# A change to a kernel

A Trainium2 kernel in raw Bass. Each change is traced through the code before it is run; then its result is given, and at the end why.

## The inputs

From the reference program:

~~~python
D_MODEL = 1024
BATCH = 1
SEQ = 256
DEPTH = 1
RET_WIDTH = D_MODEL
RET_HEADS = 8
RET_HEAD_DIM = RET_WIDTH // RET_HEADS
RET_CHUNK = 128
ROPE_BASE = 10000.0
LRU_WIDTH = D_MODEL
LRU_BLOCKS = 8
LRU_BLOCK_DIM = LRU_WIDTH // LRU_BLOCKS
LRU_C = 8.0
CONV_WIDTH = 4
MIX_WIDTH = RET_WIDTH + LRU_WIDTH
IN_SPLITS = (RET_WIDTH, 2 * RET_WIDTH, 3 * RET_WIDTH, 4 * RET_WIDTH, 4 * RET_WIDTH + LRU_WIDTH)
IN_WIDTH = 4 * RET_WIDTH + 2 * LRU_WIDTH
NORM_EPS = 1e-6
DEPTH_2 = 2
CTX_LEN = 256
GRID_W = 64
N_BRANCH = 3
BRANCH_W = D_MODEL // 2
HEAD_DIM = 64
ML_HEADS = 4
ML_HEAD_DIM = BRANCH_W // ML_HEADS
ML_CHUNK = 64
GQA_HEADS = BRANCH_W // HEAD_DIM
GQA_KV_HEADS = 2
GQA_GROUP = GQA_HEADS // GQA_KV_HEADS
NA_HEADS = BRANCH_W // HEAD_DIM
NA_WIN_R = 8
NA_WIN_C = 16
Q_BLOCK = 128
ROPE_THETA = 10000.0
FFN_DIM = ((8 * D_MODEL // 3 + 127) // 128) * 128
CONV_K = 3
EPS = 1e-6
IN_SPLITS_2 = tuple(sum(IN_SIZES[:i + 1]) for i in range(len(IN_SIZES) - 1))
def setup_inputs(seed=0):
    out = dict(first_inputs(seed))
    for name, value in second_inputs(seed + 1).items():
        if name != "x":
            out[name + "_2"] = value
    return out
def setup_inputs(seed=0):
    import zlib
    import numpy as np
    out = dict(_drawn_inputs(seed))
    spreads = {}
    factors = {'conv_b': 2.829,
     'gate_a_b': 34.225,
     'gate_x_b': 23.445,
     'g_post_ffn_2': 2.762,
     'g_ml_out_2': 3.097,
     'g_q_2': 8.0,
     'g_k_2': 8.0,
     'na_rpb_2': 25.557,
     'conv_b_2': 5.458}
    for name, (base, spread) in spreads.items():
        noise = np.random.default_rng([zlib.crc32(name.encode()), seed]).standard_normal(out[name].shape)
        drawn = base * np.exp(spread * noise) if base else spread * noise
        out[name] = jnp.asarray(drawn.astype(out[name].dtype))
    for name, factor in factors.items():
        out[name] = (out[name] * factor).astype(out[name].dtype)
    return out
~~~

## The kernel

This version passes the check below. Parts that the changes do not touch are left out, as marked.

~~~python
from contextlib import ExitStack
import numpy as np
import concourse.bass as bass
from concourse import mybir
F32 = mybir.dt.float32
F32R = mybir.dt.float32r
ACT = mybir.ActivationFunctionType
ALU = mybir.AluOpType
AX = mybir.AxisListType
P = 128
D = 1024
KD = D // P
T = 256
NT = T // P
TT = 2 * T
COLS = 512
KP = 2
RING = 4
# ... lines 19 to 25 stand in the diff
MH = 4
AH = 8
HD = 64
BW = 512
FF = 2816
FB = FF // P
# ... lines 32 to 66 left out
def stream():
    out = chunk("w_in", 0, 0, 12)
    for first, end in ((KD, 2 * KD), (0, KD // 2), (KD // 2, KD)):
        for c in range(2):
            out += [("w_out", 0, c, k) for k in range(first, end, KP)]
    for l in range(LAYERS):
        out += chunk("w_in_2", l, 0, 9)
        for b in range(3):
            for half in range(2):
                out += chunk("w_in_2", l, 9 + 2 * b + half, 10 + 2 * b + half)
                out += chunk("w_branch", l, 2 * b + half, 2 * b + half + 1, BW // P)
        out += chunk("w_out_2", l, 0, 2)
        out += chunk("w_up", l, 0, FB // 2)
        out += chunk("w_down", l, 0, 2, FB)
    return out
NPIECES = len(stream())
FIRST_MERGE = stream().index(("w_in_2", 0, 9, 0))
LAST_OUT = stream().index(("w_out", 0, 0, KD // 2))
FIRST_UP = stream().index(("w_up", 0, 0, 0))
def mod_after():
    at = [3, 3, 8, 10, 12, 15, 20, 21, 23, 26, 28, 36, 37, 41, 42, 46]
    for half in range(6):
        first = FIRST_MERGE + 6 * half
        at += [first + 4 + i for i in range(4)] if half < 4 else [first + 3 + i // 2 for i in range(8)]
    for n in range(4 * (FB // 2)):
        at += [FIRST_UP + 3 + n] * (1 + (n >= 28 and n % 4 == 0))
    return at
def build(nc, wst, mods_in, c_in, x_in, ctx_in, vec_in, tab_in, rot_in, decay_in, gatew_in, rowg_in, gout_in, bias_in, out, plan,
          planning):
    es = ExitStack()
    base = (nc.sbuf_base + 31) // 32 * 32
    KB = 1024
    def sb(name, shape, at, dt=F32):
# ... lines 100 to 103 left out
    w_raw = sb("w_raw", [P, RING, KP * COLS], 48 * KB)
    w_hi = sb("w_hi", [P, RING, KP, COLS], 64 * KB, F32R)
    w_lo = sb("w_lo", [P, RING, KP, COLS], 80 * KB, F32R)
    R = 96 * KB
# ... lines 108 to 130 left out
    S = R
# ... lines 132 to 134 left out
    aq = sb("aq", [P, 2 * NT, BW], S)
# ... lines 136 to 145 left out
    gkT = sb("gkT", [P, 2, TT], R + 64.0625 * KB)
# ... lines 147 to 157 left out
    at = [C]
# ... lines 159 to 182 left out
    junk_mix = sb("junk_mix", [P, 4, COLS], R + 48.0625 * KB)
    junk_ffn = sb("junk_ffn", [P, 4, COLS], 32 * KB)
# ... lines 185 to 191 left out
    bank = [es.enter_context(nc.psum_tensor(f"bank{b}", [P, 512], F32)) for b in range(8)]
    bank_filled = [es.enter_context(nc.semaphore(f"bank_filled{b}")) for b in range(8)]
# ... lines 194 to 200 stand in the diff
    rot_loaded = es.enter_context(nc.semaphore("rot_loaded"))
    gatew_loaded = es.enter_context(nc.semaphore("gatew_loaded"))
    decay_loaded = es.enter_context(nc.semaphore("decay_loaded"))
    rowg_loaded = es.enter_context(nc.semaphore("rowg_loaded"))
    x_loaded = [es.enter_context(nc.semaphore(f"x_loaded{t}")) for t in range(NT)]
    ctx_loaded = es.enter_context(nc.semaphore("ctx_loaded"))
    gout_loaded = es.enter_context(nc.semaphore("gout_loaded"))
    bias_loaded = [es.enter_context(nc.semaphore(f"bias_loaded{s}")) for s in range(4)]
    out_stored = es.enter_context(nc.semaphore("out_stored"))
    c_loaded = es.enter_context(nc.semaphore("c_loaded"))
    mod_loaded = [es.enter_context(nc.semaphore(f"mod_loaded{s}")) for s in range(MOD_SLOTS)]
    mod_used = es.enter_context(nc.semaphore("mod_used"))
    class Counter:
        def __init__(self, name):
            self.name, self.sem, self.n = name, es.enter_context(nc.semaphore(name)), 0
# ... lines 216 to 302 left out
    pieces = [0]
    def take(pe, key, pool="rot"):
# ... lines 305 to 311 left out
    def filled(key):
# ... lines 313 to 337 left out
    class Steps:
# ... lines 339 to 353 left out
        def mark(self, counter, key):
            plan[(counter.name, key)] = self.at
    A, W = Steps("act_chain"), Steps("dve_chain")
    with nc.Block() as block:
        @block.sync
        def _(sp):
            sp.dma_start(tab[:], tab_in).then_inc(tab_loaded, 16)
            sp.dma_start(vec[:], vec_in).then_inc(vec_loaded, 16)
            after = mod_after()
            m = 0
# ... lines 364 to 370 stand in the diff
                    sp.dma_start(c_rows[:], c_in).then_inc(c_loaded, 16)
                if p == 2 * RING - 1:
                    sp.dma_start(gatew[:], gatew_in).then_inc(gatew_loaded, 16)
                if p == 4 * RING - 1:
                    sp.dma_start(decay[:], decay_in).then_inc(decay_loaded, 16)
                    sp.dma_start(rowg[:], rowg_in).then_inc(rowg_loaded, 16)
                while m < len(after) and after[m] <= p:
                    if m >= MOD_SLOTS:
                        sp.wait_ge(mod_used, m - MOD_SLOTS + 1)
                    sp.dma_start(mod_w[:, m % MOD_SLOTS, :], mods_in[m]).then_inc(mod_loaded[m % MOD_SLOTS], 16)
                    m += 1
        @block.gpsimd
        def _(pool):
            def split_lo(i, s, first):
# ... lines 385 to 396 stand in the diff
                for s in range(RING):
                    split_lo(i, s, False)
        @block.tensor
        def _(pe):
            def gemm(banks, tiles, x_hi, x_lo, weights_stationary, beside=None, inputs=None,
# ... lines 402 to 404 left out
                n = tiles // KP
                at = pieces[0]
                order = [([p], banks) for p in range(n - RING if by_bank else n)]
                if by_bank:
                    order += [(range(n - RING, n), [bank_]) for bank_ in banks]
                for some, of in order:
                    for p in some:
                        s = (at + p) % RING
# ... lines 413 to 419 stand in the diff
                            if key not in held:
                                held[key] = take(pe, key, pool) if opens else psum(key)
                            for i, (oc, wc, xcols) in enumerate(subs):
                                for kk in range(KP):
                                    k = p * KP + kk
                                    for t, (w, x) in enumerate(((w_hi, x_hi), (w_hi, x_lo), (w_lo, x_hi))):
# ... lines 426 to 430 left out
                            if key == banks[-1][0]:
# ... lines 432 to 434 left out
                            elif p == n - 1 and closes:
                                mm.then_inc(*filled(key))
# ... lines 437 to 447 left out
            def gemm_tok(key, tts, x_hi, x_lo, tiles=KD, cols=COLS, at=0, **more):
                per = 512 // cols
                banks = []
# ... lines 451 to 457 left out
            for g in range(KD // 2):
# ... lines 459 to 463 left out
                mm.then_inc(*filled(("xT", g)))
            xs = slice(0, T)
            def gate(n):
# ... lines 467 to 471 left out
                mm.then_inc(*filled(("gate", n)))
            def ret_scores(h):
# ... lines 474 to 478 left out
                mm.then_inc(*filled(("rs", h)))
            def ret_out(h):
# ... lines 481 to 486 left out
                mm.then_inc(*filled(("ro", h)))
            def ret_turn(h):
# ... lines 489 to 492 left out
                mm.then_inc(*filled(("ry", h)))
# ... lines 494 to 523 left out
            def out_last():
                at = pieces[0]
                for t in range(NT):
                    for c in range(2):
                        key = (("out", c), t)
                        for p in range(2):
                            n = at + 2 * c + p
# ... lines 531 to 537 stand in the diff
                                for i, (w, x) in enumerate(((w_hi, mix_hi), (w_hi, mix_lo), (w_lo, mix_hi))):
                                    mm = pe.matmul(psum(key)[:], x[:, k, t * P:(t + 1) * P], w[:, n % RING, kk, :],
# ... lines 540 to 542 left out
                        if t == NT - 1:
                            plan[("filled", key)] = ("piece", 0, at + 2 * (c + 1), at + 2 * (c + 1))
                        else:
                            mm.then_inc(*filled(key))
                            b, count = plan[("filled", key)][1:3]
                            plan[("filled", key)] = ("bank", b, count, at + 1)
# ... lines 549 to 567 left out
            for c in range(2):
                gemm_tok(("out", c), [0, 1], mix_hi, mix_lo, tiles=4, opens=False, closes=False,
                         inputs=None if c else lambda p: drained_at(("ry", KP * p + KP - 1)))
            out_last()
            def norm_T(l, which, tts):
                for t in tts:
                    pe.wait_ge(*xn_ready.at((l, which, t)))
                for k in range(KD):
# ... lines 576 to 578 left out
                    mm.then_inc(*filled(("nT", l, which, k)))
            def normed(l, which):
                return lambda p: hT_ready.at((l, which, KP * p + KP - 1))
            def spread(l, which, sets):
                pe.wait_ge(*gcol_ready.at((l, which)))
                for s in sets:
                    for half in range(2):
# ... lines 586 to 590 left out
                        mm.then_inc(*filled(("spread", l, which, s, half)))
            for l in range(LAYERS):
                last = l == LAYERS - 1
                every = slice(0, TT)
                tts = list(range(4))
                q_tts = [2, 3] if last else tts
# ... lines 597 to 599 left out
                def turn_heads():
                    for t in q_tts:
                        pe.wait_ge(*aq_ready.at((l, t)))
                    for j in range(4):
# ... lines 604 to 606 left out
                        mm.then_inc(*filled(("gqT", l, j)))
                    for t in tts:
                        pe.wait_ge(*ak_ready.at((l, t)))
                    for j in range(2):
# ... lines 611 to 613 left out
                        mm.then_inc(*filled(("gkT", l, j)))
                def attention(kind, q_, k_, v_, prob):
                    pe.wait_ge(*drained_at((("nv", l), 3) if kind == "na" else ("gkT", l, 1)))
# ... lines 617 to 619 left out
                    def a_scores(u):
# ... lines 621 to 626 left out
                        mm.then_inc(*filled((kind, "s", l, h, t)))
                    def a_turn(u):
# ... lines 629 to 633 left out
                        mm.then_inc(*filled((kind, "t", l, h, t)))
                    def a_out(u):
# ... lines 636 to 646 left out
                        if h % 2 == 1 and t == q_tts[-1]:
                            mm.then_inc(*filled((kind, "o", l, h // 2)))
# ... lines 649 to 659 left out
                banks = [((("kv", l), g), [(slice(j * T, (j + 1) * T), slice(0, T),
                                           slice((2 * g + j) * P, (2 * g + j + 1) * P)) for j in range(2)])
                         for g in range(2)]
                outs = [(key, take(pe, key), subs, False) for key, subs in banks]
                gkey = ("gates", l)
                outs.append((gkey, take(pe, gkey), [(every, slice(T, T + P), every)], True))
# ... lines 666 to 672 stand in the diff
                        for n, (oc, wc, xcols) in enumerate(subs):
                            for kk in range(KP):
                                k = p * KP + kk
                                for t, (w, x) in enumerate(((w_hi, hT_hi), (w_hi, hT_lo), (w_lo, hT_hi))):
# ... lines 677 to 680 left out
                        if p == KD // KP - 1 and key != gkey:
                            mm.then_inc(*filled(key))
                    mm.then_inc(piece_used, 1)
                    if p == KD // KP - 1:
# ... lines 685 to 704 left out
                mm.then_inc(*filled(("acol", l)))
                pe.wait_ge(*drained_at((("mv", l), 3)))
                pe.wait_ge(*drained_at(("acol", l)))
                def ml_rows(h):
                    for d in range(2):
# ... lines 710 to 714 left out
                        mm.then_inc(*filled(("mb", l, h, d)))
                def ml_scores(h, s):
# ... lines 717 to 719 left out
                    mm.then_inc(*filled(("ms", l, h, s)))
                def ml_out(h, d):
                    pe.wait_ge(*ml_w_ready.at((l, h)))
                    for g in range(len(q_tts) // 2):
# ... lines 724 to 730 left out
                        mm.then_inc(*filled(("mh", l, h, d, g)))
# ... lines 732 to 755 left out
                        gemm_T(("br", l, b, half), qs, yT_hi, yT_lo, tiles=BW // P, beside=beside)
                def turn_mlstm():
                    pe.wait_ge(*ml_y.at(l))
                    for h in range(MH):
# ... lines 760 to 762 left out
                        mm.then_inc(*filled(("my", l, h)))
# ... lines 764 to 783 left out
        def _(act):
            a = nc.scalar
            def split_hi(upto):
                while hi_done[0] < min(upto, NPIECES):
                    p = hi_done[0]
                    act.wait_ge(raw_loaded[p % RING], 16 * (p // RING + 1))
                    if p >= RING:
                        act.wait_ge(piece_used, p - RING + 1)
                    a.activation(w_hi[:, p % RING].rearrange("p k n -> p (k n)"), w_raw[:, p % RING, :],
                                 ACT.Copy).then_inc(hi_ready, 1)
                    hi_done[0] += 1
            def ahead(key):
                split_hi(plan.get(("filled", key), (0, 0, 0, 0))[3] + RING - 1)
# ... lines 797 to 846 left out
            def tok(c, dst, func):
                half = slice(0, COLS) if c < 6 else slice(COLS, D)
                for g in range(2):
# ... lines 850 to 852 left out
                    a.activation(dst[:, g, half], psum(key)[:], func).then_inc(*A.drain(key))
# ... lines 854 to 857 left out
            def ret_mix(h):
                ahead(("ry", h))
                act.wait_ge(*filled_at(("ry", h)))
                a.activation(mix_hi[:, h, :], psum(("ry", h))[:, 0:T], ACT.Copy).then_inc(*A.tell(ret_hi, h))
# ... lines 862 to 934 left out
            def output(l, which, w, tts, o, junk, gains, nxt):
                for c in range(2):
                    for g, t in enumerate(tts):
# ... lines 938 to 940 left out
                        if c == 0:
                            if which == "mix" and g == 0:
                                act.wait_ge(*merged_ready.at((l, KD - 1)))
                            a.activation(o[:, t, 0:COLS], psum(key)[:], ACT.Copy).then_inc(*A.next())
# ... lines 945 to 956 left out
                    if c == 0:
                        if which == "ffn":
                            act.wait_ge(*fT_ready.at((l, FB // 2 - 1)))
# ... lines 960 to 967 left out
            for l in range(LAYERS):
                last = l == LAYERS - 1
                tts = list(range(4))
                q_tts = [2, 3] if last else tts
                t0 = q_tts[0] * P
                nq = TT - t0
# ... lines 974 to 1069 left out
                for g, t in enumerate(q_tts):
# ... lines 1071 to 1073 left out
                    a.activation(aq[:, t, :], psum(key)[:], ACT.Copy).then_inc(*A.drain(key))
# ... lines 1075 to 1084 left out
                for j in range(2):
# ... lines 1086 to 1088 left out
                    a.activation(gkT[:, j, :], psum(key)[:], ACT.Copy).then_inc(*A.drain(key))
# ... lines 1090 to 1097 left out
                a.activation(zo[:, q_tts[0]:, :], zo[:, q_tts[0]:, :], ACT.Sigmoid).then_inc(*A.tell(zo_ready, l))
# ... lines 1099 to 1128 left out
                def merge(b, beside=None):
                    per = 512 // nq
                    for half in range(2):
                        def gate(g, key):
# ... lines 1133 to 1143 left out
                        if half == 1 and b < 2:
# ... lines 1145 to 1147 left out
                            act.wait_ge(*filled_at((("br", l, b, 1), 4 // per - 1)))
# ... lines 1149 to 1163 left out
                for c in range(FB // 2 + lag):
                    if c < FB // 2:
                        for g in range(4 // per):
# ... lines 1167 to 1171 left out
                            for j in range(per):
                                q = g * per + j
                                blk = 2 * c + q % 2 + (FB if q >= 2 else 0)
                                a.activation(conv[:, q, conv_cols(c)], psum(key)[:, j * nq:(j + 1) * nq], ACT.Identity,
                                             scale=V(f"ffn_w{l}", 2 * FB + blk), bias=V(f"ffn_b{l}", blk))\
# ... lines 1177 to 1185 left out
                output(l, "ffn", "down", q_tts, o_ffn, junk_ffn, gain_ffn, None if last else (l + 1, "mix"))
            act.wait_ge(out_stored, 32)
# ... lines 1188 to 1193 stand in the diff
            dve.wait_ge(*root_ready.at("b1"))
# ... lines 1195 to 1199 left out
            for g in range(KD // 2):
                dve.wait_ge(*xT_hi_ready.at(g))
                v.tensor_tensor(xT_lo[:, 2 * g:2 * g + 2, :], xt_tmp[:, 2 * g:2 * g + 2, :],
                                xT_hi[:, 2 * g:2 * g + 2, :].bitcast(F32), ALU.subtract).then_inc(*W.tell(xT_ready, g))
# ... lines 1204 to 1206 left out
            v.tensor_tensor(lam[:, 2, :], lam[:, 2, :], lam[:, 3, :], ALU.add).then_inc(*W.next())
# ... lines 1208 to 1217 stand in the diff
                    for s in range(sets):
# ... lines 1219 to 1225 left out
            def mod_ops(n):
                for _ in range(n):
                    next(mods, None)
            def mod_bias(l, j0, j1, sets, done):
                dve.wait_ge(mod_used, done)
# ... lines 1231 to 1236 stand in the diff
                for half in (slice(0, HD), slice(HD, P)):
                    src = slice(HD, P) if half.start == 0 else slice(0, HD)
                    v.tensor_tensor(rot_tmp[half, :, :], ps[src, :, :], rot[src, 1, :].unsqueeze(1).to_broadcast([HD, 2, T]), ALU.mult)\
# ... lines 1240 to 1242 left out
                dve.wait_ge(*W.last())
# ... lines 1244 to 1249 stand in the diff
                for j in range(1, 4):
                    dve.wait_ge(*W.last())
                    v.scalar_tensor_tensor(xc[:, n, :], xlT[:, n, j:j + T], V("conv_w", 8 * j + n), xc[:, n, :],
# ... lines 1253 to 1266 stand in the diff
                    v.bn_stats(bnst[:, t, 0:6], ps[:, t * P:(t + 1) * P]).then_inc(*W.next())
# ... lines 1268 to 1271 left out
            def ret_norm(h):
# ... lines 1273 to 1277 left out
                dve.wait_ge(*ret_root.at(h))
# ... lines 1279 to 1284 stand in the diff
                                    bnst[:, 2 + h % 2, 2 + t:3 + t], ALU.subtract, ALU.mult)\
                        .then_inc(*(W.drain(key) if t == NT - 1 else W.next()))
            def ret_gate(h):
                dve.wait_ge(*W.last())
# ... lines 1289 to 1294 stand in the diff
            def rotated(c, dst, ready, i):
# ... lines 1296 to 1304 stand in the diff
                dve.wait_ge(*lru_hi.at(n))
                v.tensor_tensor(mix_lo[:, HEADS + n, :], xc[:, n, :], mix_hi[:, HEADS + n, :].bitcast(F32), ALU.subtract)\
                    .then_inc(*W.tell(lru_y, n))
            dve.wait_ge(*c_ready.at(0))
            mod_ops(4)
            for n in range(4):
                conv_block(n)
            mod_ops(2)
            for n in range(4, HEADS):
                conv_block(n)
            mod_ops(2)
# ... lines 1316 to 1325 left out
            mod_ops(2)
# ... lines 1327 to 1335 left out
            mod_ops(2)
# ... lines 1337 to 1342 stand in the diff
            ret_norm(1)
# ... lines 1344 to 1361 left out
            mod_ops(4)
            rotated(8, qT, q_ready, 2)
            mod_ops(4)
            rotated(9, kT, k_ready, 2)
            mod_ops(2)
            ret_decay(4)
            mod_ops(2)
            ret_decay(5)
            ret_norm(4)
# ... lines 1371 to 1376 stand in the diff
            ret_decay(7)
# ... lines 1378 to 1385 left out
            mod_ops(2)
            mod_bias(0, 0, 16, 2, 16)
# ... lines 1388 to 1393 stand in the diff
                W.mark(h1_ready, t)
# ... lines 1395 to 1423 left out
            def norm(l, which, tts):
                o = 0 if which == "mix" else 3
# ... lines 1426 to 1431 stand in the diff
                    parts = [(1, T, TT)] if t0 else [(0, 0, T), (1, T, TT)]
# ... lines 1433 to 1440 left out
            def norm_lo(l, which, k, t0):
                dve.wait_ge(*hT_hi_ready.at((l, which, k)))
# ... lines 1443 to 1457 stand in the diff
                    v.tensor_tensor(o[:, t, COLS:D], psum(key)[:], gains[:, t // 2, COLS:D], ALU.mult).then_inc(*W.drain(key))
# ... lines 1459 to 1467 left out
            for l in range(LAYERS):
                last = l == LAYERS - 1
                tts = list(range(4))
                q_tts = [2, 3] if last else tts
                t0 = q_tts[0] * P
                nq = TT - t0
# ... lines 1474 to 1476 left out
                if l == 0:
                    norm_gains(0, "mix")
                    for t in tts:
                        norm_tile(0, "mix", t)
                norm(l, "mix", tts)
                sq = gprob[:, 0, :]
# ... lines 1483 to 1488 stand in the diff
                    dve.wait_ge(*W.last())
# ... lines 1490 to 1539 left out
                def attention(kind, prob):
                    units = [(h, t) for h in range(AH) for t in q_tts]
# ... lines 1542 to 1546 left out
                    def maxes(u):
                        h, t = units[u]
# ... lines 1549 to 1554 stand in the diff
                                load_bias(h)
                                dve.wait_ge(*W.last())
# ... lines 1557 to 1589 left out
                def gate_rows():
# ... lines 1591 to 1608 left out
                    v.tensor_tensor(rows[0:G, 0, :], rows[0:G, 0, :], rows[0:G, 3, :], ALU.subtract).then_inc(*W.next())
# ... lines 1610 to 1621 left out
                    v.scalar_tensor_tensor(rows[0:G, 3, :], rows[0:G, 3, :], -1.0, rows[0:G, 4, :], ALU.mult, ALU.subtract)\
# ... lines 1623 to 1627 left out
                for _ in attention("ga", gprob):
                    next(rows_steps, None)
# ... lines 1630 to 1646 stand in the diff
                    for u0, u1 in ml_ranges(d, s, t0 // P):
                        if u0 <= s * P < u1:
# ... lines 1649 to 1657 left out
                        ins.then_inc(*(W.drain(key) if fin and s == 3 else W.next()))
                    W.mark(ml_e, (l, h, d, s))
# ... lines 1660 to 1665 stand in the diff
                            dve.wait_ge(*ml_exp.at((l, h, d, s)))
                            w_ = ml_w[:, d, s, u0:u1]
                            v.tensor_tensor(w_, psum(key)[:, u0:u1], w_, ALU.mult)\
                                .then_inc(*(W.drain(key) if n == len(parts) - 1 else W.next()))
                    W.mark(ml_w_ready, (l, h))
# ... lines 1671 to 1676 stand in the diff
                        v.tensor_copy(rs[:, 48:50], ps[:, :, P]).then_inc(*W.next())
# ... lines 1678 to 1721 left out
                for t in q_tts:
# ... lines 1723 to 1725 left out
                                               ALU.mult, ALU.mult).then_inc(*W.next())
# ... lines 1727 to 1732 stand in the diff
                W.mark(yT_ready, (l, 0))
                def merge(b, beside=None):
                    per = 512 // nq
                    banks = 4 // per
                    for half in range(2):
                        for n in range(KD // KP * banks):
                            if beside:
                                beside.slot()
                            if l == 0 and (b == 2 or n % 2):
                                mod_ops(1)
                        for p in range(BW // P // KP):
                            for g in range(banks):
                                if p == BW // P // KP - 1:
                                    branch(b, half, g, per)
                                if beside:
                                    beside.slot()
                        if b == 2:
                            W.mark(merged_sum, (l, half))
# ... lines 1751 to 1756 stand in the diff
                                            ALU.subtract).then_inc(*W.next())
# ... lines 1758 to 1764 stand in the diff
                    m = merged[:, 4 * half + g * per:4 * half + (g + 1) * per, t0:TT]
                    if b == 0:
                        v.tensor_tensor(m, ps, gate, ALU.mult).then_inc(*W.drain(key))
                        W.mark(gate_used, (l, b, half, g))
                    else:
                        v.tensor_tensor(gate, ps, gate, ALU.mult).then_inc(*W.drain(key))
                        dve.wait_ge(*W.last())
                        v.tensor_tensor(m, m, gate, ALU.add).then_inc(*W.tell(gate_used, (l, b, half, g)))
                na = Beside(attention("na", nprob), NA_EVERY, NA_SKIP if last else 2 * NA_SKIP)
                merge(0, na)
# ... lines 1775 to 1780 stand in the diff
                if l == 0:
                    mod_bias(0, 16, 48, 2, 48)
                    post_gains(0, "mix")
                post(l, "mix", "wo", q_tts, o_mix, gain_mix, (l, "ffn"))
                norm(l, "ffn", q_tts)
                per = 512 // nq
# ... lines 1787 to 1792 stand in the diff
                        for tap in (0, 2):
                            if tap == 2:
                                dve.wait_ge(*W.last())
                            for j in range(per):
                                q = g * per + j
                                blk = 2 * c + q % 2 + (FB if q >= 2 else 0)
                                ps = psum(key)[:, j * nq:(j + 1) * nq].rearrange("p (s t) -> p s t", t=T)
                                cv = conv[:, q, conv_cols(c)].rearrange("p (s t) -> p s t", t=T)
                                src, dst = (ps[:, :, 0:T - 1], cv[:, :, 1:T]) if tap == 0 else (ps[:, :, 1:T], cv[:, :, 0:T - 1])
                                v.scalar_tensor_tensor(dst, src, V(f"ffn_w{l}", tap * 2 * FB + blk), dst, ALU.mult, ALU.add)\
# ... lines 1803 to 1805 left out
                    if done >= 0:
# ... lines 1807 to 1810 left out
                        v.tensor_tensor(fT_lo[:, 2 * done:2 * done + 2, t0:TT], a_,
                                        fT_hi[:, 2 * done:2 * done + 2, t0:TT].bitcast(F32), ALU.subtract)\
                            .then_inc(*W.tell(fT_ready, (l, done)))
                if not last:
                    mod_ops(2 * MOD_BLOCKS)
                    mod_bias(1, 0, BOTH_MODS, 2, 96)
                    mod_bias(1, BOTH_MODS, MOD_BLOCKS, 1, 96)
                post(l, "ffn", "down", q_tts, o_ffn, gain_ffn, None if last else (l + 1, "mix"))
    es.close()
def pieces_of(w, cols):
    w = np.asarray(w)
    cols = np.asarray(cols)
    block = np.where(cols >= 0, w[:, np.maximum(cols, 0)], np.zeros((), w.dtype))
    return block.reshape(-1, KP, P, COLS).transpose(0, 2, 1, 3).reshape(-1, P, KP * COLS)
def chunk_columns(name, c):
    r = np.arange
    if name == "w_in":
        first = [8, 9, 0, 2, 4, 6, 10, 11, 1, 3, 5, 7][c]
        return r(first * COLS, (first + 1) * COLS)
    if name == "w_in_2":
        mq, mk, mv, mo, mg = 0, BW, 2 * BW, 3 * BW, 4 * BW
        aq = mg + 16
        ak, av = aq + BW, aq + BW + P
        nq = av + P
        zg = nq + 3 * BW
# ... lines 1836 to 1883 left out
def shape_tables():
# ... lines 1885 to 1893 left out
    half = HD // 2
# ... lines 1895 to 1919 left out
def kernel(**inputs):
# ... lines 1921 to 1951 left out
    plan = {}
# ... lines 1953 to 1957 left out
~~~

## The check

Each version is built for the chip and then run in the instruction-level simulator with its race detector on. The run must end, and the outputs must be finite and agree with the reference within bounds. A version can fail by a data race, a semaphore race, a deadlock, NaN or inf, wrong values, a read of memory that it has not written, or a refusal by the build. The simulator fills memory that was never written with NaN and refuses most reads of bytes that still belong to an earlier tile.

## Change 1, to the kernel above

~~~diff
--- before.py
+++ after.py
@@ -19,7 +19,6 @@
 RET_EVERY, RET_SKIP, GA_EVERY, ML_EVERY, NA_EVERY, NA_SKIP = 4, 2, 1, 1, 2, 8
 MOD_BLOCKS = 6 * D // P
 MOD_SLOTS = 2
-LO_PARTS = 4
 BOTH_MODS = 2 * KD
 EPS = 1e-6
 HEADS = 8
@@ -194,7 +193,8 @@
     bank_drained = [es.enter_context(nc.semaphore(f"bank_drained{b}")) for b in range(8)]
     raw_loaded = [es.enter_context(nc.semaphore(f"raw_loaded{s}")) for s in range(RING)]
     hi_ready = es.enter_context(nc.semaphore("hi_ready"))
-    lo_ready = es.enter_context(nc.semaphore("lo_ready"))
+    lo0_ready = es.enter_context(nc.semaphore("lo0_ready"))
+    lo1_ready = es.enter_context(nc.semaphore("lo1_ready"))
     piece_used = es.enter_context(nc.semaphore("piece_used"))
     tab_loaded = es.enter_context(nc.semaphore("tab_loaded"))
     vec_loaded = es.enter_context(nc.semaphore("vec_loaded"))
@@ -364,7 +364,8 @@
             for p in range(NPIECES):
                 s = p % RING
                 if p >= RING:
-                    sp.wait_ge(lo_ready, LO_PARTS * (p - RING + 1))
+                    sp.wait_ge(lo0_ready, p - RING + 1)
+                    sp.wait_ge(lo1_ready, p - RING + 1)
                 sp.dma_start(w_raw[:, s, :], wst[p]).then_inc(raw_loaded[s], 16)
                 if p == RING - 1:
                     sp.dma_start(rot[:], rot_in).then_inc(rot_loaded, 16)
@@ -385,12 +386,8 @@
                 pool.wait_ge(hi_ready, i * RING + s + 1)
                 if not first:
                     pool.wait_ge(piece_used, (i - 1) * RING + s + 1)
-                for q in range(LO_PARTS):
-                    n = KP * COLS // LO_PARTS
-                    part = slice(q * n, (q + 1) * n)
-                    nc.gpsimd.tensor_tensor(w_lo[:, s].rearrange("p k n -> p (k n)")[:, part], w_raw[:, s, part],
-                                            w_hi[:, s].rearrange("p k n -> p (k n)")[:, part].bitcast(F32),
-                                            ALU.subtract).then_inc(lo_ready, 1)
+                nc.gpsimd.tensor_tensor(w_lo[:, s, 0, :], w_raw[:, s, 0:COLS], w_hi[:, s, 0, :].bitcast(F32),
+                                        ALU.subtract).then_inc(lo0_ready, 1)
             for s in range(RING):
                 split_lo(0, s, True)
             with pool.Fori(1, NPIECES // RING) as i:
@@ -413,7 +410,8 @@
                         pieces[0] = at + p + 1
                         if of[0][0] == banks[0][0]:
                             pe.wait_ge(hi_ready, at + p + 1)
-                            pe.wait_ge(lo_ready, LO_PARTS * (at + p + 1))
+                            pe.wait_ge(lo0_ready, at + p + 1)
+                            pe.wait_ge(lo1_ready, at + p + 1)
                             if inputs is not None:
                                 pe.wait_ge(*inputs(p))
                         for key, subs in of:
@@ -531,7 +529,8 @@
                             pieces[0] = max(pieces[0], n + 1)
                             if t == 0:
                                 pe.wait_ge(hi_ready, n + 1)
-                                pe.wait_ge(lo_ready, LO_PARTS * (n + 1))
+                                pe.wait_ge(lo0_ready, n + 1)
+                                pe.wait_ge(lo1_ready, n + 1)
                                 pe.wait_ge(*drained_at(("ry", 5 + KP * p)))
                             for kk in range(KP):
                                 k = 4 + KP * p + kk
@@ -666,7 +665,8 @@
                 for p in range(KD // KP):
                     s = pieces[0] % RING
                     pe.wait_ge(hi_ready, pieces[0] + 1)
-                    pe.wait_ge(lo_ready, LO_PARTS * (pieces[0] + 1))
+                    pe.wait_ge(lo0_ready, pieces[0] + 1)
+                    pe.wait_ge(lo1_ready, pieces[0] + 1)
                     pieces[0] += 1
                     pe.wait_ge(*normed(l, "mix")(p))
                     for key, ps, subs, stationary in outs:
@@ -1188,6 +1188,16 @@
         @block.vector
         def _(dve):
             v = nc.vector
+            lo_done = [0]
+            def split_lo(upto):
+                while lo_done[0] < min(upto, NPIECES):
+                    p = lo_done[0]
+                    dve.wait_ge(hi_ready, p + 1)
+                    v.tensor_tensor(w_lo[:, p % RING, 1, :], w_raw[:, p % RING, COLS:KP * COLS],
+                                    w_hi[:, p % RING, 1, :].bitcast(F32), ALU.subtract).then_inc(lo1_ready, 1)
+                    lo_done[0] += 1
+            def ahead(key):
+                split_lo(plan.get(("filled", key), (0, 0, 0, 0))[3] + RING - 1)
             v.memset(zero[:], 0.0).then_inc(*W.next())
             v.memset(eps[:], EPS).then_inc(*W.tell(eps_ready, 0))
             v.memset(xlT[:, :, 0:3], 0.0).then_inc(*W.next())
@@ -1208,10 +1218,12 @@
             dve.wait_ge(*W.last())
             v.tensor_scalar(lam[:, 0, :], lam[:, 2, :], -8.0, None, ALU.mult).then_inc(*W.next())
             v.tensor_scalar(lam[:, 1, :], lam[:, 2, :], -16.0, None, ALU.mult).then_inc(*W.tell(lam_scaled, 0))
+            after = mod_after()
             def modulations():
                 for m in range(LAYERS * MOD_BLOCKS):
                     l, j = divmod(m, MOD_BLOCKS)
                     sets = 2 if l == 0 or j < BOTH_MODS else 1
+                    split_lo(after[m] - 1)
                     dve.wait_ge(mod_loaded[m % MOD_SLOTS], 16 * (m // MOD_SLOTS + 1))
                     if m:
                         dve.wait_ge(mod_used, m)
@@ -1231,6 +1243,7 @@
                 b = V(f"b_mod{l}", j0, j1 - j0).unsqueeze(2).to_broadcast([P, j1 - j0, sets])
                 v.tensor_tensor(modT[:, l, j0:j1, 0:sets], modT[:, l, j0:j1, 0:sets], b, ALU.add).then_inc(*W.next())
             def rotate(key, dst, b, rotated, tk):
+                ahead(key)
                 dve.wait_ge(*filled_at(key))
                 dve.wait_ge(rot_loaded, 16)
                 ps = psum(key)[:].rearrange("p (b t) -> p b t", b=2)
@@ -1244,6 +1257,7 @@
                 v.tensor_tensor(dst[:, b:b + 2, :], dst[:, b:b + 2, :], rot_tmp[:], ALU.add).then_inc(*W.tell(rotated, tk))
                 dve.wait_ge(*W.last())
             def conv_block(n):
+                ahead((("in", n // 4), n % 4 // 2))
                 dve.wait_ge(*drained_at((("in", n // 4), n % 4 // 2)))
                 v.tensor_scalar(xc[:, n, :], xlT[:, n, 0:T], V("conv_w", n), V("conv_b", n), ALU.mult, ALU.add)\
                     .then_inc(*W.next())
@@ -1253,14 +1267,17 @@
                                            ALU.mult, ALU.add).then_inc(*(W.tell(conv_ready, n) if j == 3 else W.next()))
             def ret_decay(h):
                 key = ("rs", h)
+                ahead(key)
                 dve.wait_ge(*filled_at(key))
                 ps = psum(key)
                 if h >= 2:
+                    ahead(("ro", h - 2))
                     dve.wait_ge(*filled_at(("ro", h - 2)))
                 v.tensor_tensor(sT[:, h % 2, 0:T], ps[:, 0:T], decay[:, h, :], ALU.mult).then_inc(*W.next())
                 v.tensor_tensor(sT[:, h % 2, T:T + P], ps[:, T:T + P], decay[:, h, 0:P], ALU.mult).then_inc(*W.drain(key))
             def ret_stats(h):
                 key = ("ro", h)
+                ahead(key)
                 dve.wait_ge(*filled_at(key))
                 ps = psum(key)
                 for t in range(NT):
@@ -1279,6 +1296,7 @@
                 v.reciprocal(bnst[:, 2 + h % 2, 2:4], bnst[:, h % 2, 6:8]).then_inc(*W.next())
                 dve.wait_ge(*W.last())
                 if h >= 2:
+                    ahead(("ry", h - 2))
                     dve.wait_ge(*filled_at(("ry", h - 2)))
                 for t in range(NT):
                     v.tensor_scalar(onrm[:, h % 2, t * P:(t + 1) * P], ps[:, t * P:(t + 1) * P], mu[:, t:t + 1],
@@ -1289,6 +1307,7 @@
                 o = onrm[:, h % 2, :].rearrange("p (t c) -> p t c", t=NT)
                 v.tensor_tensor(o, o, sg[:, :, h * P:(h + 1) * P], ALU.mult).then_inc(*W.tell(ret_y, h))
             def ret_lo(h):
+                ahead(("ry", h))
                 dve.wait_ge(*ret_hi.at(h))
                 v.tensor_tensor(mix_lo[:, h, :], psum(("ry", h))[:, 0:T], mix_hi[:, h, :].bitcast(F32), ALU.subtract)\
                     .then_inc(*W.drain(("ry", h)))
@@ -1296,9 +1315,11 @@
                 for g in range(2):
                     rotate((("in", c), g), dst, 2 * (i + g), ready, i + g)
             def lru_input(n):
+                ahead(("gate", n))
                 dve.wait_ge(*drained_at(("gate", n)))
                 v.tensor_tensor(lru_i[:, n, :], lru_i[:, n, :], xc[:, n, :], ALU.mult).then_inc(*W.tell(lru_ix, n))
             def lru_gating(n):
+                ahead((("in", 6 + n // 4), n % 4 // 2))
                 dve.wait_ge(*drained_at((("in", 6 + n // 4), n % 4 // 2)))
                 v.tensor_tensor(xc[:, n, :], xc[:, n, :], glT[:, n, :], ALU.mult).then_inc(*W.tell(lru_gated, n))
             def lru_lo(n):
@@ -1337,6 +1358,7 @@
             ret_decay(1)
             ret_norm(0)
             for g in range(2):
+                ahead((("in", 5), g))
                 dve.wait_ge(*drained_at((("in", 5), g)))
             ret_gate(0)
             ret_decay(2)
@@ -1371,6 +1393,7 @@
             ret_decay(6)
             ret_norm(5)
             for g in range(2):
+                ahead((("in", 11), g))
                 dve.wait_ge(*drained_at((("in", 11), g)))
             ret_gate(4)
             ret_gate(5)
@@ -1388,6 +1411,7 @@
             for t in range(NT):
                 for c in range(2):
                     key = (("out", c), t)
+                    ahead(key)
                     dve.wait_ge(*filled_at(key))
                     r = resid[1][:, t, c * COLS:(c + 1) * COLS]
                     v.tensor_tensor(r, psum(key)[:], r, ALU.add).then_inc(*W.drain(key))
@@ -1426,6 +1450,7 @@
                 t0 = tts[0] * P
                 for k in range(KD):
                     key = ("nT", l, which, k)
+                    ahead(key)
                     dve.wait_ge(*filled_at(key))
                     if k >= 4:
                         dve.wait_ge(*hT_hi_ready.at((l, which, k - 4)))
@@ -1443,15 +1468,18 @@
                 v.tensor_tensor(hT_lo[:, k, t0:TT], ptmp[:, k % 4, t0:TT], hT_hi[:, k, t0:TT].bitcast(F32), ALU.subtract)\
                     .then_inc(*W.tell(hT_ready, (l, which, k)))
             def post(l, which, w, tts, o, gains, nxt):
+                ahead(("spread", l, which, tts[-1] // 2, 1))
                 dve.wait_ge(*gain_ready.at((l, which)))
                 if nxt is not None:
                     norm_gains(*nxt)
                     post_gains(*nxt)
                 for g, t in enumerate(tts):
+                    ahead(((w, l, 0), g))
                     dve.wait_ge(*drained_at(((w, l, 0), g)))
                     v.tensor_tensor(o[:, t, 0:COLS], o[:, t, 0:COLS], gains[:, t // 2, 0:COLS], ALU.mult).then_inc(*W.next())
                 for g, t in enumerate(tts):
                     key = ((w, l, 1), g)
+                    ahead(key)
                     dve.wait_ge(*stat_ready.at((l, which, t)))
                     v.tensor_tensor(ss[:, 24 + t:25 + t], ss[:, 8 + 2 * t:9 + 2 * t], ss[:, 9 + 2 * t:10 + 2 * t], ALU.add)\
                         .then_inc(*W.tell(post_ms, (l, which, t)))
@@ -1483,6 +1511,7 @@
                 if last:
                     v.memset(ss[:, 8:24], 1.0).then_inc(*W.next())
                 for g, t in enumerate(q_tts):
+                    ahead((("aq", l), g))
                     dve.wait_ge(*drained_at((("aq", l), g)))
                     dve.wait_ge(*W.last())
                     v.tensor_tensor(sq, aq[:, t, :], aq[:, t, :], ALU.mult).then_inc(*W.next())
@@ -1549,6 +1578,7 @@
                         nk = TT if t >= 2 else T
                         key = (kind, "s", l, h, t)
                         ps = psum(key)
+                        ahead(key)
                         dve.wait_ge(*filled_at(key))
                         if kind == "na" and t >= 2:
                             if h >= 4 and t == 2:
@@ -1630,17 +1660,21 @@
                 for _ in rows_steps:
                     pass
                 key = ("acol", l)
+                ahead(key)
                 dve.wait_ge(*filled_at(key))
                 v.tensor_copy(acol[:].rearrange("p t j g -> p (t j g)"), psum(key)[:, 0:8 * G]).then_inc(*W.drain(key))
                 W.mark(acol_ready, l)
                 v.memset(mv[:, :, :, P:P + 1], 1.0).then_inc(*W.next())
                 dve.wait_ge(*floor_ready.at(l))
+                ahead(("gkT", l, 1))
                 dve.wait_ge(*drained_at(("gkT", l, 1)))
                 def ml_exponents(h, d, s):
                     mask = tab[:, TAT["causal"]:TAT["causal"] + P] if d == 0 else tab[:, TAT["anticausal"]:TAT["anticausal"] + P]
                     key = ("mb", l, h, d)
+                    ahead(key)
                     dve.wait_ge(*filled_at(key))
                     if h:
+                        ahead(("mh", l, h - 1, d, len(q_tts) // 2 - 1))
                         dve.wait_ge(*filled_at(("mh", l, h - 1, d, len(q_tts) // 2 - 1)))
                     ac = acol[:, s, 0, 32 * d + h:32 * d + h + 1]
                     ops = []
@@ -1660,6 +1694,7 @@
                 def ml_weights(h):
                     for s in range(4):
                         key = ("ms", l, h, s)
+                        ahead(key)
                         dve.wait_ge(*filled_at(key))
                         parts = [(d, u0, u1) for d in range(2) for u0, u1 in ml_ranges(d, s, t0 // P)]
                         for n, (d, u0, u1) in enumerate(parts):
@@ -1671,6 +1706,7 @@
                 def ml_norm(h, d):
                     for g in range(len(q_tts) // 2):
                         key = ("mh", l, h, d, g)
+                        ahead(key)
                         dve.wait_ge(*filled_at(key))
                         ps = psum(key)[:, 0:2 * (P + 1)].rearrange("p (t e) -> p t e", t=2)
                         ta = q_tts[2 * g]
@@ -1727,6 +1763,7 @@
                 W.mark(ml_y, l)
                 for h in range(MH):
                     key = ("my", l, h)
+                    ahead(key)
                     dve.wait_ge(*yT_hi_ready.at((l, 0, h)))
                     v.scalar_tensor_tensor(yT_lo[:, h, t0:TT], psum(key)[:, t0:TT], V(f"g_ml{l}", h),
                                            yT_hi[:, h, t0:TT].bitcast(F32), ALU.mult, ALU.subtract).then_inc(*W.drain(key))
@@ -1751,6 +1788,7 @@
                     if b < 2:
                         if b == 1:
                             beside.finish()
+                        ahead((("br", l, b, 1), banks - 1))
                         for j in range(4):
                             dve.wait_ge(*yT_hi_ready.at((l, b + 1, j)))
                             v.tensor_tensor(yT_lo[:, j, t0:TT], (gqT, nqT)[b][:, j, t0:TT], yT_hi[:, j, t0:TT].bitcast(F32),
@@ -1758,7 +1796,9 @@
                         W.mark(yT_ready, (l, b + 1))
                 def branch(b, half, g, per):
                     key = (("br", l, b, half), g)
+                    ahead(key)
                     dve.wait_ge(*filled_at(key))
+                    ahead((("zg", l, b, half), g))
                     dve.wait_ge(*drained_at((("zg", l, b, half), g)))
                     gate = ptmp[:, g * per:(g + 1) * per, t0:TT]
                     ps = psum(key)[:].rearrange("p (b t) -> p b t", b=per)
@@ -1775,6 +1815,7 @@
                 merge(1, na)
                 merge(2)
                 for k in range(KD):
+                    ahead((("br", l, 2, 1), 4 // (512 // nq) - 1))
                     dve.wait_ge(*merged_hi.at((l, k)))
                     v.tensor_tensor(hT_lo[:, k, t0:TT], merged[:, k, t0:TT], hT_hi[:, k, t0:TT].bitcast(F32), ALU.subtract)\
                         .then_inc(*W.tell(merged_ready, (l, k)))
@@ -1787,6 +1828,7 @@
                 for c in range(FB // 2 + lag):
                     for g in range(4 // per if c < FB // 2 else 0):
                         key = (("up", l, c), g)
+                        ahead(key)
                         if not last:
                             mod_ops(2 if c < 4 or (c > 6 and g == 0) else 1)
                         dve.wait_ge(*conv_mid.at((l, c, g)))
~~~

### Trace

1. Hunks in order.
   - `LO_PARTS` is removed, and `lo_ready` becomes `lo0_ready` and `lo1_ready`.
   - The sync loop that reloads `w_raw[:, s]` waits on both.
   - gpsimd's `split_lo` writes only `w_lo[:, s, 0, :]`, with one increment.
   - Three PE sites (`gemm`, `out_last`, the kv/gates loop) wait on both semaphores.
   - The vector block gets its own `split_lo` (half kk=1, incrementing `lo1_ready`) and `ahead`.
   - `modulations` calls `split_lo(after[m] - 1)`.
   - About thirty vector waits get an `ahead(key)` in front of them.

2. Coverage of the bytes. A piece has KP*COLS = 1024 columns. Pool subtracts `w_raw[:, s, 0:COLS]` and `w_hi[:, s, 0, :]` into half 0. Vector subtracts `w_raw[:, p % RING, COLS:KP * COLS]` and `w_hi[:, p % RING, 1, :]` into half 1. The flat view "p (k n)" puts k=0 in 0:512 and k=1 in 512:1024, so the halves are disjoint and complete. Every `w_lo` half has a writer before PE reads it with kk = 0 and 1.

3. Operand legality. The vector subtract has two SBUF inputs and an SBUF output, all starting at partition 0. The Trainium skill's quadrant hang needs inputs that start in different quadrants, so it does not arise. The dtypes are those Pool already uses: fp32 data, a bitcast F32 input and an F32R output. No buffer is added and the net addition is one semaphore. The subtract shares the read port with Pool's, which the skill describes as blocking and therefore as time only.

4. Can the new vector write of `w_lo` overtake PE's reading of the old piece? Pool has an explicit `piece_used` wait; vector has only `dve.wait_ge(hi_ready, p + 1)`. For p=4, ACT runs `act.wait_ge(piece_used, p - RING + 1)`, that is piece_used >= 1, before the activation that increments `hi_ready` to 5. So hi_ready >= 5 implies that PE finished piece 0. For p=0..3 no earlier reader exists. ACT is strict FIFO and its increments sit on the activations, so counts arrive in piece order. The ordering is transitive through ACT.

5. Reload of `w_raw`. For p=4, sync waits for lo0_ready >= 1 and lo1_ready >= 1. Both subtracts of piece 0 have then read the raw bytes, and both waited for hi_ready >= 1, so ACT's read is finished too. A middle trip, p=20, needs both at 17. Each semaphore has a single incrementing engine working in piece order, so no wait can be met by the wrong increment. Requiring both counts separately also avoids a shared sum that one half could fill early.

6. PE waits. At piece n, PE waits for hi, lo0 and lo1 >= n+1 in all three consumers. In `gemm` the waits stand under `of[0][0] == banks[0][0]`; in the by-bank tail the first bank covers the last four pieces, and later banks reuse them before `piece_used` is incremented. No weight read escapes.

7. The main question is liveness. Vector is in order and now feeds PE, so any vector wait that needs PE beyond `lo_done` stops everything. For a key filled with pieces[0] = n, `ahead` splits through n + RING - 1 = n+3 pieces, so the last index is n+2. That needs hi_ready n+3, hence piece_used >= n-1. PE records `pieces[0] = at + p + 1` on entering piece p, so a fill inside that piece has n-1 earlier pieces finished. The count is just met.

8. The by-bank tail is a special case. The first bank is filled while `piece_used` lags by up to four. The later banks are opened on the earlier pieces (`held[key]`) or in the same pass, and their weights are already split, so PE can finish them without this vector drain where the banks were taken up front. `out_last` records at+1 for t=0, giving at+4: all four pieces it holds. For t=1, c=0 it records at+2, giving at+5: hi index at+4 needs piece_used >= at+1. Both fit.

9. Modulations. The list has 16 + 32 + 48 = 96 entries, equal to LAYERS * MOD_BLOCKS with two layers, so `after[m]` stays in range. Sync issues modulation m after loading piece after[m], which needs lo counts of after[m]-3. `split_lo(after[m] - 1)` supplies after[m]-1. For m=0, after=3: two pieces, and the first four loads need no lo. For m=2, after=8: seven pieces, exactly what `ahead` of ("in",0) gave (4+3). In the up loop, entry n demands FIRST_UP+2+n, while `ahead(key)` for chunk c has already taken FIRST_UP+4c+7, so the demand lies behind.

10. Can the extra demand deadlock with ACT? Vector now wants hi of index n+2 at keys that only vector reads, such as ("rs", h) and the rotated chunks. ACT supplies hi only when its own `split_hi` runs. For a rotated chunk with n=12, vector wants hi_ready 15; ACT's `ahead` for ("in",1) gives 11, so ACT must reach a later key without needing a vector result that follows. ACT's order there is in the lines left out. This is a residual risk that the print does not settle.

11. Vector waits that have no `ahead` directly in front. `stat_ready`, `conv_mid` and `gain_ready` come after one. `hT_hi_ready` follows `ahead(nT)`. `ret_root` follows `ahead(ro)`. `lru_hi` follows `lru_gating`. The kv and gates waits inside lines 1490 to 1608 are left out; if that chunk came after aq, its four pieces would exceed the three granted. The chunk order against aq is not visible, so this stays open.

12. The tail. The last `ahead` is in `post` for ("down", 1, 1), where n is NPIECES; `min(upto, NPIECES)` stops there. The split precedes the wait on that key's results, so PE gets its last pieces. The lookup `plan.get` reads entries that the tensor block, traced earlier in the same build, has already written.

13. Weighing. Data ordering closes through `hi_ready` and the two lo semaphores. The riskiest new access is vector's write of `w_lo[:, p % RING, 1, :]`, closed by ACT's `piece_used` wait before `hi_ready`. What remains is a possible deadlock in hidden ACT or kv lines. The printed counts fit everywhere, so the forecast is a pass, with deadlock as the main alternative.

Verdict before the run: it passes the check (chance of passing: 69 in 100).

### Result

The version deadlocked.

~~~text
DeadlockException: Deadlock detected!
simulate(): machine quiescent with 30 timeline(s) still parked — deadlock:
  core 0 I-13917: parked on SemWait { wait: SyncWait { sync_type: semaphore, id: 118, ant_name: Some("raw_loaded2"), wait_mode: sem_ge_imm, wait_value: Some(608), wait_reg: None }, receive_overhead_ns: 4 }
  core 0 I-1427: parked on SemWait { wait: SyncWait { sync_type: semaphore, id: 120, ant_name: Some("hi_ready"), wait_mode: sem_ge_reg, wait_value: None, wait_reg: Some("Pool_tmp_1423") }, receive_overhead_ns: 8 }
  core 0 I-17572: parked on SemWait { wait: SyncWait { sync_type: semaphore, id: 120, ant_name: Some("hi_ready"), wait_mode: sem_ge_imm, wait_value: Some(151), wait_reg: None }, receive_overhead_ns: 7 }
  core 0 I-6465: parked on SemWait { wait: SyncWait { sync_type: semaphore, id: 109, ant_name: Some("bank_drained1"), wait_mode: sem_ge_imm, wait_value: Some(33), wait_reg: None }, receive_overhead_ns: 29 }
[cut]
~~~

## Trying a fix

`raw_loaded2` at 608 is `split_hi` for piece 150; `hi_ready` at 151 fits the vector engine's `split_lo` for that piece. The likely PE wait, `bank_drained1`, only follows. The sync queue's line is cut. `FIRST_UP` is 144. For `("up", 0, 0)` the count is 148, so the added `ahead(key)` wants 151 pieces. After piece 149 the sync queue must issue modulation 50 (`after` is 147 + 2), which waits for `mod_used` 49. Only 48 are done: modulation 48 comes from `mod_ops` behind `ahead(key)`. The ring is closed; step 9 compared only the pieces. A repair can do modulation 48 first. Moving `ahead(key)` behind `mod_ops` keeps the lookahead, whereas a smaller one could starve PE. The printed merge calls `mod_ops` before `branch` already.

~~~diff
--- before.py
+++ after.py
@@ -1829,7 +1829,7 @@
                     for g in range(4 // per if c < FB // 2 else 0):
                         key = (("up", l, c), g)
-                        ahead(key)
                         if not last:
                             mod_ops(2 if c < 4 or (c > 6 and g == 0) else 1)
+                        ahead(key)
                         dve.wait_ge(*conv_mid.at((l, c, g)))
                         for tap in (0, 2):
~~~

At `g == 0` of chunk c, `ahead` needs the piece at `FIRST_UP` + 4c + 6, hence the modulation of key 4c, which is now issued; from chunk 7 both of that key's are. `mod_ops` itself asks for `FIRST_UP` + 4c + 2 pieces, within the preceding grant of 4c + 3. No semaphore or access changes. The remaining risk is a second deadlock in the down projection or in layer 1, which the first run never reached; layer 0's similar stages did pass. Chance of passing: 77 in 100.

The patched version passed the check.

The pass confirms the order: `mod_used` can reach 49 before vector demands piece 150, and no second deadlock shows in the down projection or layer 1, though the patched version was not run on a chip. The patch cures the fault. Both halves of the split and the lookahead stay; all that is given up is that the pieces which `ahead(key)` newly takes, the chunk's last one and three of the next chunk, are split before the chunk's first `mod_ops` call. The printed lines show no other place to mend.

## Why change 1 failed

The rule comes from the code's own waits. The sync queue is in order and issues every modulation that `mod_after` places behind a piece before it loads the next piece. When vector blocks on a piece, it must therefore already have done the modulations whose slots are reused before that piece.

Before the change vector owed no split, so it reached the `mod_ops` call of key `(("up", 0, 0), 0)` without waiting for piece 150. ACT's `ahead` could ask for pieces early, because vector still freed the modulation slots. A chip would hang as well, since the Trainium skill's page "Debugging Trainium Hangs" names unsatisfiable semaphore waits as a cause.

The trace in hindsight. Step 9 went wrong. For the up loop it asked only whether `split_lo(after[m] - 1)` demands more than vector has already split, and closed with "so the demand lies behind". The opposite direction was never run: whether sync can load the pieces that `ahead(key)` demands before vector performs the next modulation. The lines `while m < len(after) and after[m] <= p:` and `sp.wait_ge(mod_used, m - MOD_SLOTS + 1)` show that piece loads queue behind modulation loads.

Step 5 traced the reload of `w_raw` with its lo counts alone and left `mod_used` out. Step 7 tested liveness only against `piece_used`, and declared "The count is just met" without asking whether the raw piece could arrive. Steps 10 and 13 did name deadlock as the alternative, but looked for it in ACT's order and the kv chunk. Step 13's "The printed counts fit everywhere" is false, since the printed counts alone give this cycle. Step 4, which orders vector's write through ACT, holds, and the patched version leaves that ordering as it was.

To carry over. When an engine is made to run ahead on streamed pieces, check every other load on the issuing queue in between: if one of those waits for a buffer that the same engine frees later, compute the last piece that can arrive and compare it with the run-ahead.
